# A change to a kernel

A Trainium2 kernel in raw Bass. Each change is traced through the code before it is run; then its result is given, and at the end why.

## The inputs

From the reference program:

~~~python
D_MODEL = 1024
BATCH = 1
SEQ = 1024
DEPTH = 1
DEC_BATCH = 8
DEC_SEQ = 1
PAST_LEN = 4096
PAGE_SIZE = 128
ATTN_WIDTH = D_MODEL // 2
POOL_WIDTH = D_MODEL - ATTN_WIDTH
N_HEADS = 8
HEAD_DIM = ATTN_WIDTH // N_HEADS
POOL_WINDOWS = (2, 4, 8, 16)
N_POOL_GROUPS = len(POOL_WINDOWS)
POOL_GROUP_DIM = POOL_WIDTH // N_POOL_GROUPS
POOL_STATE_LEN = max(POOL_WINDOWS) - 1
D_FF = -(-8 * D_MODEL // 768) * 256
IN_COLS = 3 * ATTN_WIDTH + N_HEADS + POOL_WIDTH
QBLOCK = 128
DEEPNORM_ALPHA = (2.0 * DEPTH) ** 0.25
DEEPNORM_BETA = (8.0 * DEPTH) ** -0.25
LN_EPS = 1e-5
NEG_INF = -1e30
kernel_name = "hymba_fox_poolformer_deepnorm_step"
~~~

The reference program's inputs, by name, type and shape:

~~~text
x_prompt: float32 [1, 1024, 1024]
x_sample: float32 [8, 1, 1024]
cache_k: float32 [1, 320, 128, 8, 64]
cache_v: float32 [1, 320, 128, 8, 64]
cache_logf: float32 [1, 320, 128, 8]
state_pool: float32 [1, 8, 15, 512]
page_table: int32 [8, 32]
w_in: float32 [1, 1024, 2056]
b_f: float32 [1, 8]
w_pool: float32 [1, 4, 128, 128]
pool_scale: float32 [1, 512]
w_o: float32 [1, 1024, 1024]
ln1_g: float32 [1, 1024]
ln1_b: float32 [1, 1024]
w_gate: float32 [1, 1024, 2816]
w_up: float32 [1, 1024, 2816]
w_down: float32 [1, 2816, 1024]
ln2_g: float32 [1, 1024]
ln2_b: float32 [1, 1024]
~~~

## The kernel

This version passes the check below. Parts that the changes do not touch are left out, as marked.

~~~python
from contextlib import ExitStack
import numpy as np
import concourse.bass as bass
from concourse import mybir
F32 = mybir.dt.float32
F32R = mybir.dt.float32r
I32 = mybir.dt.int32
U32 = mybir.dt.uint32
ALU = mybir.AluOpType
ACT = mybir.ActivationFunctionType
AX = mybir.AxisListType
P = 128
D = 1024
KC = D // P
ROWS = 1024
RT = ROWS // P
NB = 8
H = 8
HD = 64
AW = H * HD
PAIRS = H // 2
STEPS = 2 * RT
GROUPS = 4
STATE = 15
NPAGE = 32
CH = 4
NCH = NPAGE // CH
KP = 2
# ... lines 29 to 35 stand in the diff
FT = DFF // P
SCALE = HD ** -0.5
ALPHA = 2.0 ** 0.25
EPS = 1e-5
NEG = -1e30
HALF = 512
NWT = 3 * PAIRS + GROUPS
WS = 3
OC = 4
OCW = D // OC
XW = ROWS + NB
TH = XW // 3
LASTW = TH - NB
TBANKS = (2, 3, 7)
TILES = list(range(3 * PAIRS)) + [3 * PAIRS + g for g in reversed(range(GROUPS))]
CATORDER = (0, 1, 2, 7, 6, 5, 3, 4)
SLOTS = PAIRS * STEPS
def product_steps():
    share = [RT + 4 - s % RT for s in range(STEPS) for _ in range(2)]
    chunks, last = {}, {}
    for p in range(PAIRS):
        positions = range(3 * p + 3, 3 * p + 6) if p + 1 < PAIRS else range(3 * PAIRS, NWT)
        steps = [(n, m, k) for n in positions for m in range(3) for k in range(KC)]
        at = 0
        for c in range(2 * STEPS):
            to = len(steps) * sum(share[:c + 1]) // sum(share)
            chunks[p, c] = steps[at:to]
            for n, m, k in steps[at:to]:
                last[n] = STEPS * p + c // 2
            at = to
    return chunks, last
CHUNKS, LASTSLOT = product_steps()
ENTRY = {n + WS: x for n, x in LASTSLOT.items() if n + WS < NWT}
MIXSLOT = {STEPS * (PAIRS - 1) + 8: 3, STEPS * (PAIRS - 1) + 11: 2, STEPS * (PAIRS - 1) + 14: 1}
PAIR = 2
NPAIR = FT // PAIR
def segments():
    order = [("G", 0)]
    for j in range(NPAIR):
        order += [("U", 2 * j), ("G", 2 * j + 1), ("U", 2 * j + 1)]
        order += [("G", 2 * j + 2)] if j + 1 < NPAIR else []
        order += [("D", j)]
    begin, end, u = {}, {}, 0
    for seg in order:
        begin[seg] = u
        u += 2 * RT if seg[0] == "D" else KC
        end[seg] = u
    return order, begin, end, u
SEGS, BEGIN, END, UNITS = segments()
END["G", 0] = BEGIN["U", 0] + KC // 2
HRT = RT // 2
OUTPUT = [(i, c) for c in range(OC) for i in range(HRT)]
OUTPUT += [(i, c) for c in (1, 3) for i in range(HRT, RT)] + [(i, c) for i in range(HRT, RT) for c in (2, 0)]
OCHUNK = (0, 1, 2, 3, 0)
OINDEX = {ic: n for n, ic in enumerate(OUTPUT)}
# ... lines 91 to 97 stand in the diff
OWN, COLUMNS, MAXIMUM, KEEP, HEADMAX = WIN - 5, WIN - 3, WIN - 2, WIN - 2, WIN - 1
LATE = NB * NKP - EARLY
KMUL = tuple(2 + ((NB - 1) * WIN - 18) * n // (LATE - 1) for n in range(LATE))
KRED = tuple(u + 3 for u in KMUL)
Q_LOAD = tuple(KMUL[NKP * n + NKP - 1] + 1 for n in range(NB - NE))
ROWMAX, G_LOAD = WIN - 9, WIN - 6
ESLOTS = [x for x in range(8, 48) if x % STEPS not in (0, 1, 11, 12, 13)]
EMUL = tuple(ESLOTS[n * len(ESLOTS) // EARLY] for n in range(EARLY))
ERED = tuple(x + 1 for x in EMUL)
TGROUPS = -(-FT // 4)
TS = 3
def sample_steps():
    order = []
    for g in range(TGROUPS):
        order += [("GU", g, r) for r in range(parts("GU", g))]
        order += [("D", g - 1, r) for r in range(parts("D", g - 1))] if g >= 1 else []
    order += [("D", TGROUPS - 1, r) for r in range(parts("D", TGROUPS - 1))]
    units = {step: TSTART + SPAN_S * n // (len(order) - 1) + 3 * (n >= parts("GU", 0)) for n, step in enumerate(order)}
    return units, [units["GU", g, parts("GU", g) - 1] + 2 for g in range(TGROUPS)]
def parts(kind, g):
    full = 4 * g + 4 <= FT
    return {"GU": (2, 4), "D": (1, 2)}[kind][full]
CSPAD = NB * WIN
MIX, RESID, SQRT1, SCALE1, FACTORS1, OFFSETS1 = (CSPAD + n for n in (2, 11, 12, 13, 14, 18))
TURN1, TURNED1, TSTART = (CSPAD + n for n in (20, 21, 22))
SPAN_S = BEGIN["D", NPAIR - 1] - 11 - TSTART
STEPS_S, SUMS = sample_steps()
STREAM = [("W", n, 0) for n in range(4)] + list(STEPS_S)
TINDEX = {step: n for n, step in enumerate(STREAM)}
SUNIT = {("W", n, 0): MIX + 2 * n for n in range(4)} | STEPS_S
NORM2 = BEGIN["D", NPAIR - 1] + 2
SAMPLE2 = max(SUNIT.values()) + 2
LNVEC2 = BEGIN["U", FT - 1] + 2
LAST = max(SAMPLE2 + 8, NORM2 + 2 * RT + 4)
def weight_order():
    order = [("G", 0, 0), ("U", 0, 0)]
    for j in range(NPAIR):
        f = 2 * j
        if j >= 1:
            order += [("U", f, END["U", f - 1])]
        order += [("G", f + 1, END["G", f]), ("D", f, END["D", j - 1] if j >= 1 else END["G", 0])]
        order += [("U", f + 1, END["U", f]), ("D", f + 1, END["U", f])]
# ... lines 140 to 152 left out
def build(nc, t):
    ctx = ExitStack()
    with ctx:
# ... lines 156 to 159 left out
        XH = sb("XH", [P, KC, XW], F32R)
        XL = sb("XL", [P, KC, XW], F32R)
        WR = sb("WR", [P, WS, D])
        WH = sb("WH", [P, WS, D], F32R)
        WL = sb("WL", [P, WS, D], F32R)
        R2 = sb("R2", [P, 6, D], F32R)
        ACC = sb("ACC", [P, RT, D])
        AR = sb("AR", [P, 10 * D + 16])
# ... lines 168 to 209 left out
        SC_d = nc.dram_tensor("SC_d", (NE, P, NPAGE * H), F32).ap()
        S = PSM[:, 0:2, :].rearrange("p a n -> p (a n)")
        def third(n, m):
            return PSM[:, TBANKS[(3 * n + m) % 3], 0:TH]
        def tile_slot(n):
            return (n + 2) % WS
# ... lines 216 to 229 left out
        def raw_weight(e):
            return (e + 2) % WS
        def weight_slot(kind, f):
            if kind == "D":
                return (WH[:, 2, :], WL[:, 2, :]) if f % 2 == 0 else (R2[:, 4, :], R2[:, 5, :])
            n = "GU".index(kind)
            return WH[:, n, :], WL[:, n, :]
        def weight_source(kind, f):
            return t["ffn"][f, "GUD".index(kind)]
# ... lines 239 to 250 left out
        VST = AR[:, 8 * D:9 * D]
        KN = AR[:, 9 * D:10 * D]
        VN = [ACC[:, 5, :], AR[:, 7 * D:8 * D]]
        QX = ACC[:, 6, :]
        KX = [ACC[:, 7, :], ACC[:, 4, :]]
# ... lines 256 to 260 left out
        scanmask = VN[1]
        cum = PR[:].rearrange("p t h -> p (t h)")[:, 0:P]
        SST = sc[:, 0:NWT * NB].rearrange("p (j b) -> p j b", b=NB)
        KE_SLOTS = [ACC[:, 2, :], ACC[:, 3, :], WR[:, 2, :], WR[:, 1, :]]
        EARLY_SCORES = [PR[:], PDN[:].rearrange("p a q n -> p (a q n)").rearrange("p (t h) -> p t h", h=H)]
        WIN_AT = (8 * D + 8, 9 * D + 16)
        SN = AR[0:NB, 2 * D:2 * D + NWT * P]
# ... lines 268 to 280 left out
        def raw_product(n, m):
            kind, p = n % 3, n // 3
            dst = ACC[:, TILES[n] - 3 * PAIRS + GROUPS, :] if n >= 3 * PAIRS else (QX, KX[p % 2], VST)[kind]
            return dst[:, m * TH:min((m + 1) * TH, ROWS)]
        KR = [AR[:, n * D:(n + 1) * D] for n in range(KS)]
        LATE_SCORES = AR[:, KS * D:(KS + 1) * D].rearrange("p (b t h) -> p b t h", b=4, t=NPAGE)
        def scores_of(b):
            return SC[:] if b < NE or b == NB - 1 else LATE_SCORES[:, b - NE]
# ... lines 289 to 304 left out
        order, torder = ["F"], ["F", ("kn", 0)]
        for x, p, s in slots():
            order += [("s", x)] if x < SLOTS else []
            torder += [("g", x - 4)] if x in (4, 5) else []
            torder += [("vn", p)] if s == 1 and p < PAIRS else []
            torder += [("ct", p - 1)] if s == 2 and p >= 1 else []
            torder += [("kn", p + 1)] if s == 11 and p + 1 < PAIRS else []
# ... lines 312 to 314 left out
        T = numbered(torder + [("ct", PAIRS - 1), ("sn", 0), ("sn", 1), "un"] + [("x1", i) for i in range(RT)])
# ... lines 316 to 319 left out
        def raw_slot(e):
            return e % WS if e < KC + 2 * WS else 0
# ... lines 322 to 325 left out
        xswf_ld, small_ld, raw_ld = sem("xswf_ld"), sem("small_ld"), [sem(f"raw_ld{n}") for n in range(WS)]
# ... lines 327 to 329 left out
        s_full, s_free, pt_full, pt_free, o_full, o_free = (
            sem(n) for n in ("s_full", "s_free", "pt_full", "pt_free", "o_full", "o_free"))
        tb_full, tb_free = sem("tb_full"), sem("tb_free")
# ... lines 333 to 339 left out
        kn_st, vn_st, e_done, inv_done = sem("kn_st"), sem("vn_st"), sem("e_done"), sem("inv_done")
        pads, u_win, u_tail, d_done = sem("pads"), sem("u_win"), sem("u_tail"), sem("d_done")
# ... lines 342 to 348 left out
        ffn_ld = [sem(f"ffn_ld{n}") for n in range(WS)]
# ... lines 350 to 369 left out
        def _(sp):
# ... lines 371 to 379 left out
            for dst, src in ((xs_raw, t["xsT"]), (wf_raw, t["wf"])):
                sp.dma_start(dst, src).then_inc(xswf_ld, 16)
            def entry(e):
                if e >= WS:
                    before = max(n for n in range(e) if raw_slot(n) == raw_slot(e))
                    sp.wait_ge(ent_lo, before + 1)
                if e == 1 or e > KC:
                    src = t["w_in"][TILES[0 if e == 1 else e - KC]]
                else:
                    src = t["xT"][:, max(0, e - 1), :]
                sp.dma_start(WR[:, raw_slot(e), :], src).then_inc(raw_ld[raw_slot(e)], 16)
            def row_bias(p, hh):
                sp.dma_start(NF[hh], negF_d[2 * p + hh:2 * p + hh + 1, :].to_broadcast([P, ROWS])).then_inc(nf_ld[hh], 16)
            for e in range(WS):
                entry(e)
            for dst, src in ((bfc[:], t["bf"]), (scanmask, t["scanmask"]), (cum, t["cum"]),
                             (ident[:], t["ident"]), (causal, t["causal"]), (psc[:], t["pscale"]),
                             (gumask[:], t["gumask"]), (page[:], t["page"]), (LNEW[:], t["newmask"]), (blkmask[:], t["blkmask"])):
                sp.dma_start(dst, src).then_inc(small_ld, 16)
            def query_weights(p):
                if p == 0:
                    sp.wait_ge(ent_lo, KC + WS + 1)
                elif p == 1:
                    sp.wait_ge(ent_lo, KC + 2 * WS)
# ... lines 404 to 420 left out
            for e in range(WS, KC + 2 * WS):
# ... lines 422 to 426 left out
            entry(KC + 2 * WS)
            query_weights(1)
            sp.wait_ge(cons_hi, 2)
            for dst, src in ((RC, t["rcnt"]), (SEL, t["sel"])):
                sp.dma_start(dst, src).then_inc(mix_ld, 16)
            query_weights(2)
            query_weights(3)
            for x, p, s in slots():
                if x == 6:
                    sp.wait_ge(tb_full, T["g", 1] + 1)
# ... lines 437 to 445 left out
                for n in range(2 * WS + 1, NWT):
                    if ENTRY[n - 1] + 2 == x:
# ... lines 448 to 454 left out
                for n in range(KE, EARLY):
                    if ERED[n - KE] == x:
# ... lines 457 to 461 left out
                if x == ERED[-1] + 1:
                    early_scores(NE - 1)
                    sp.wait_ge(k_mul, EARLY)
# ... lines 465 to 469 left out
            def keys(n):
                if n >= KS:
                    pages(EARLY + n, KR, n % KS, t["cache_k"], k_ld, k_red, EARLY + n - KS + 1)
                else:
                    pages(EARLY + n, KR, n, t["cache_k"], k_ld)
            def weight_tile(e):
                kind, f, _ = WORDER[e]
                if e >= WS:
                    sp.wait_ge(ffn_lo, e - WS + 1)
                sp.dma_start(WR[:, raw_weight(e), :], weight_source(kind, f)).then_inc(ffn_ld[raw_weight(e)], 16)
            sp.wait_ge(ent_lo, KC + NWT)
            sp.wait_ge(k_red, EARLY)
# ... lines 482 to 485 left out
            for i in range(HRT):
                if i == 2:
                    sp.wait_ge(tb_full, T["ct", PAIRS - 1] + 1)
                    sp.wait_ge(vn_st, 16 * PAIRS)
# ... lines 490 to 494 left out
            sp.wait_ge(tb_free, T["un"] + 1)
            queries(NE)
# ... lines 497 to 500 left out
            sp.wait_ge(sc_st, 16 * NE)
# ... lines 502 to 533 left out
            for u in range(LAST):
                b, o = divmod(u, WIN)
                for e in range(WS, len(WORDER)):
                    if WORDER[e - WS][2] + 3 == u:
# ... lines 538 to 540 left out
                if u == (NB - 1) * WIN + SUBTRACT + 3:
                    stream_tile(1)
                if u == (NB - 1) * WIN + VLOAD[-1]:
# ... lines 544 to 570 left out
                for c in range(2, NCH + 2):
                    n = b * NCH + c
                    if o == VLOAD[c - 2] and n < NB * NCH:
                        pages(n, VR, n % 2, t["cache_v"], v_ld, v_used, n - 1)
                for n in range(NE + 1, NB):
                    if u == Q_LOAD[n - NE - 1]:
                        queries(n)
                if o == SUBTRACT + 2 and b + 1 < NE:
                    sp.wait_ge(m_sub, 2 * b + 2)
                    sp.dma_start(sc, SC_d[b + 1]).then_inc(sc_ld, 16)
                if o == G_LOAD and b + 2 < NB:
                    sp.wait_ge(m_max, b + 2)
                    sp.dma_start(GB[:].rearrange("p t h -> p (t h)"), G_d[b + 2]).then_inc(gb_ld, 16)
            sp.wait_ge(e_y, 1)
            sp.dma_start(t["y_s"], xs2).then_inc(e_st, 16)
            for i in range(RT):
                if i + 1 < RT:
                    sp.wait_ge(n2_b, i + 1)
                else:
                    sp.wait_ge(n2_last, 1)
                sp.dma_start(t["y_p"][i * P:(i + 1) * P, :], ACC[:, i, :]).then_inc(y_st, 16)
            sp.wait_ge(y_st, 16 * RT)
            sp.wait_ge(e_st, 16)
            sp.wait_ge(misc_st, 16 * 4)
            sp.wait_ge(sn_st, 16 * 3)
            sp.wait_ge(kn_st, 16 * PAIRS)
            sp.wait_ge(vn_st, 16 * PAIRS)
        @block.gpsimd
        def _(pool):
            link = Chain(pool, pool_chain)
            for tile, value in ((ones, 1.0), (PN, 0.0)):
                pool.memset(tile[:], value).then_inc(consts, 1)
            pool.memset(eps[:], EPS).then_inc(consts, 1)
            pool.dma_start(page_row[:], t["page_row"]).then_inc(idx_ld, 16)
            pool.wait_ge(idx_ld, 16)
            for m in range(2):
                pool.indirect_dma_start(LF[:, m, :], None, t["logf"],
                                        bass.IndirectOffsetOnAxis(ap=page_row[:, m:m + 1].bitcast(U32), axis=0)
                                        ).then_inc(logf_ld, 16)
            pool.dma_start(t["p_s"][:, 0:STATE - 1, :], t["state3"][:, 1:STATE, :]).then_inc(misc_st, 16)
            pool.wait_ge(f_done, 2)
            pool.dma_start(negF_d, fnf[:, 0:ROWS]).then_inc(negF_st, 16)
# ... lines 613 to 623 stand in the diff
                    pool.wait_ge(ke_ld[n % KE], 16 * KP * (n // KE + 1))
                    keys = KE_SLOTS[n % KE]
                else:
                    m = n - EARLY
                    pool.wait_ge(k_ld[m % KS], 16 * KP * (m // KS + 1))
                    keys = KR[m % KS]
                if c == 0:
                    pool.wait_ge(qb_ld, 16 * (b + 1))
# ... lines 632 to 647 stand in the diff
                    pool.wait_ge(conv_lo, 6 * (p + 1) + 3)
                for n in range(2 * WS, NWT):
                    if ENTRY[n] + 2 == x and x < ESLOTS[-1]:
                        pool.wait_ge(ent_lo, KC + n + 1)
                for n in range(EARLY):
# ... lines 653 to 658 stand in the diff
            for g in reversed(range(GROUPS)):
                n = NWT - 1 - g
                pool.wait_ge(pt_free, 3 * n + 3)
                if g + 1 < GROUPS:
                    pool.wait_ge(s_full, U["w", g + 1] + 1)
                u = ACC[:, GROUPS + g, :]
                pool.tensor_copy(UT[:, g, 0:STATE], u[:, ROWS - STATE:]).then_inc(u_tail, 1)
                at = WIN_AT[0]
                link(pool.tensor_copy(AR[:, at:at + 1], u[:, 0:1]))
                ins = pool.tensor_tensor(AR[:, at + 1:at + ROWS], u[:, 1:], u[:, 0:ROWS - 1], ALU.add)
                for n in range(1, g + 1):
                    link(ins)
                    src, dst = WIN_AT[(n + 1) % 2], WIN_AT[n % 2]
                    ins = pool.tensor_tensor(AR[:, dst:dst + ROWS], AR[:, src:src + ROWS],
                                             AR[:, src - 2 ** n:src + ROWS - 2 ** n], ALU.add)
                ins.then_inc(u_win, 1)
            pool.wait_ge(tb_free, T["un"] + 1)
            pool.dma_start(t["p_p"], UN).then_inc(misc_st, 16)
            pool.wait_ge(tb_free, T["sn", 1] + 1)
            qkv = SN[:, 0:3 * PAIRS * P].rearrange("b (p c n) -> b c p n", p=PAIRS, c=3)
            for c, dst in ((1, t["k_s"]), (2, t["v_s"])):
                pool.dma_start(dst.rearrange("b (p n) -> b p n", p=PAIRS), qkv[:, c]).then_inc(sn_st, 16)
            pool.dma_start(t["p_s"][:, STATE - 1, :], SN[:, 3 * PAIRS * P:]).then_inc(sn_st, 16)
            def rest(e):
                kind, f, _ = WORDER[e]
                hi, lo = weight_slot(kind, f)
                pool.wait_ge(ffn_hi, e + 1)
                pool.tensor_tensor(lo, WR[:, raw_weight(e), :], hi.bitcast(F32), ALU.subtract).then_inc(ffn_lo, 1)
            pool.wait_ge(sc_st, 16 * NE)
            for tile, value in ((PND, 0.0), (PD, 1.0)):
                pool.memset(tile, value).then_inc(consts, 1)
            for e in range(2):
                rest(e)
            pool.wait_ge(n1_b, RT)
            pool.memset(VS, 0.0).then_inc(vs_zero, 1)
            for u in range(UNITS):
                for e in range(2, len(WORDER)):
                    if WORDER[e][2] + 1 == u:
                        rest(e)
                if u in KMUL:
                    multiply(EARLY + KMUL.index(u))
# ... lines 700 to 705 left out
        def _(act):
            def entry_hi(e):
                act.wait_ge(raw_ld[raw_slot(e)], raw_count(e))
                if e == 1 or e > KC:
                    n = 0 if e == 1 else e - KC
                    if n >= WS:
                        act.wait_ge(pt_full, 3 * (n - WS) + 3)
                    dst = WH[:, tile_slot(n), :]
                else:
                    dst = XH[:, max(0, e - 1), 0:ROWS]
                act.copy(dst, WR[:, raw_slot(e), :]).then_inc(ent_hi, 1)
            def keep(n, m):
                act.wait_ge(pt_full, 3 * n + m + 1)
                if n == 0:
                    act.wait_ge(small_lo, 2)
                elif 3 <= n < 3 * PAIRS:
                    kind, p = n % 3, n // 3
                    if kind == 0:
                        act.wait_ge(conv_lo, 6 * (p - 1) + 4)
                    elif kind == 2:
                        act.wait_ge(tb_full, T["vn", p - 1] + 1)
                    elif p >= 2:
                        act.wait_ge(conv_lo, 6 * (p - 2) + 6)
                        act.wait_ge(tb_full, T["kn", p - 2] + 1)
                elif n >= 3 * PAIRS:
                    g = TILES[n] - 3 * PAIRS
                    if g == 0:
                        act.wait_ge(tb_full, T["kn", PAIRS - 1] + 1)
                    act.wait_ge(conv_lo, 6 * (PAIRS - 1) + (6 if g == 0 else 4) if g in (0, 2) else 6 * (PAIRS - 1))
                    if g == 1:
                        act.wait_ge(ob_full, O["pv", SLOTS - STEPS - 1] + 1)
                        act.wait_ge(vn_st, 16 * (PAIRS - 1))
                if m < 2:
                    act.copy(raw_product(n, m), third(n, m)).then_inc(pt_free, 1)
                else:
                    act.copy(SST[:, TILES[n], :], third(n, m)[:, LASTW:])
                    act.copy(raw_product(n, m), third(n, m)[:, 0:LASTW]).then_inc(pt_free, 1)
            def query_hi(p, hh):
                a = slice(64 * hh, 64 * hh + 64)
                act.wait_ge(pt_free, 9 * p + 3)
                if p >= 1:
                    act.wait_ge(s_full, U["s", STEPS * (p - 1) + RT * hh + RT - 1] + 1)
                act.copy(R2[a, 3 * hh, :], QX[a, :]).then_inc(conv_hi, 1)
            def key_hi(p, hh, n):
                a, b = slice(64 * hh, 64 * hh + 64), slice(64 - 64 * hh, 128 - 64 * hh)
                act.wait_ge(pt_free, 9 * p + 6)
# ... lines 752 to 762 stand in the diff
                    act.wait_ge(g_st, 16 * NB)
                elif p == 2:
                    act.wait_ge(k_red, EARLY)
                act.copy(ACC[:, p, :], TB).then_inc(tb_free, 1)
            def output_hi(m):
                act.wait_ge(wo_ld, 16 * (m + 1))
                if m == 0:
                    act.wait_ge(pt_full, 3 * (NWT - 1))
                elif m < 3:
                    act.wait_ge(pt_full, 3 * NWT)
                    act.wait_ge(s_full, U["s", SLOTS - 1] + 1)
                else:
                    act.wait_ge(o_full, OINDEX[(HRT - 1, 0) if m == 3 else (RT - 1, 1)] + 1)
                hi = (WH[:, 0:2, :], R2[:, 0:2, :], R2[:, 4:6, :], WH[:, 0:2, :], R2[:, 0:2, :])[m]
                act.copy(hi, WR[:, 0:2, :]).then_inc(wo_hi, 1)
            def cat_rows_hi(half, k):
                act.wait_ge(pt_full, 3 * NWT)
                if k < PAIRS:
                    act.wait_ge(tb_free, T["ct", k] + 1)
                else:
                    act.wait_ge(s_free, U["w", k - GROUPS] + 1)
                hc = slice(half * HALF, (half + 1) * HALF)
                act.copy(XH[:, k, hc], ACC[:, k, hc]).then_inc(cat_hi, 1)
            act.wait_ge(xswf_ld, 32)
            act.copy(XH[:, :, ROWS:], xs_raw.rearrange("p (k n) -> p k n", k=KC)).then_inc(small_hi, 1)
            act.copy(wfH[:].rearrange("p k n -> p (k n)"), wf_raw).then_inc(small_hi, 1)
            for e in range(KC + WS):
                entry_hi(e)
            act.wait_ge(small_ld, 16 * 10)
            act.copy(identR[:], ident[:]).then_inc(cons_hi, 1)
            act.copy(causalR[:], causal).then_inc(cons_hi, 1)
            for m in range(3):
                keep(0, m)
            act.wait_ge(f_z, 1)
            act.activation(fb, fa, ACT.Exp, scale=-1.0).then_inc(f_t, 1)
            query_hi(0, 0)
            act.wait_ge(f_u, 1)
            act.activation(fa, fnf, ACT.Ln).then_inc(f_l, 1)
            for m in range(3):
                keep(1, m)
            key_hi(0, 0, 0)
            key_hi(0, 0, 1)
            query_hi(0, 1)
            key_hi(0, 1, 0)
            key_hi(0, 1, 1)
            entry_hi(KC + WS)
            for m in range(3):
                keep(2, m)
            key_rows(0)
            entry_hi(KC + WS + 1)
            entry_hi(KC + WS + 2)
            for x, p, s in slots():
                if x < SLOTS:
                    w = (x % RT + 1) * P
                    act.wait_ge(s_free, U["s", x] + 1)
                    act.activation(L[x % 2][:, 0:w], L[x % 2][:, 0:w], ACT.Exp, scale=-1.0,
                                   bias=negm[:, x % 2:x % 2 + 1], accum_out=rsum[:, x % 2:x % 2 + 1]
# ... lines 820 to 825 stand in the diff
                    for n, m, k in CHUNKS[p, 2 * s]:
                        if k == KC - 1:
                            keep(n, m)
                v = x - 1
                if 0 <= v < SLOTS and v % 2:
                    w = (v % RT + 1) * P
                    act.wait_ge(tb_full, T["t", v] + 1)
                    if v >= 2:
                        act.wait_ge(ob_full, O["pv", v - 2] + 1)
                    act.copy(PT[1][:, 0:w], TB[:, 0:w]).then_inc(tb_free, 1)
                if x < SLOTS:
                    for n, m, k in CHUNKS[p, 2 * s + 1]:
                        if k == KC - 1:
                            keep(n, m)
                if s == 10 and p + 1 < PAIRS:
                    query_hi(p + 1, 0)
                if s in (11, 12) and p + 1 < PAIRS:
                    key_hi(p + 1, 0, s - 11)
                if s == 15 and p + 1 < PAIRS:
                    query_hi(p + 1, 1)
                if s == 0 and 1 <= p < PAIRS:
                    key_hi(p, 1, 0)
                    key_hi(p, 1, 1)
                for n in range(2 * WS, NWT):
                    if ENTRY[n] == x:
                        entry_hi(KC + n)
                if x == SLOTS - 3:
                    output_hi(0)
            for k in CATORDER[:3]:
                cat_rows_hi(0, k)
            keep_pair(PAIRS - 1)
            for k in CATORDER[3:]:
                cat_rows_hi(0, k)
            output_hi(1)
            for k in CATORDER:
                cat_rows_hi(1, k)
            output_hi(2)
            def tile_hi(e):
                kind, f, _ = WORDER[e]
                act.wait_ge(ffn_ld[raw_weight(e)], 16 * (e // WS + 1))
                if e < 2:
                    act.wait_ge(o_full, OINDEX[RT - 1, 3] + 1)
# ... lines 868 to 879 left out
            def rows_hi(v):
                act.wait_ge(tb_full, T["x1", v] + 1)
# ... lines 882 to 947 left out
            for u in range(LAST):
                b, o = divmod(u, WIN)
# ... lines 950 to 978 left out
        def _(pe):
# ... lines 980 to 983 left out
            def claim_tb(n):
                if n >= 1:
                    pe.wait_ge(tb_free, n)
# ... lines 987 to 1007 left out
            def turn(src, n=RT):
                for i in range(n):
                    ins = pe.transpose(TB[:, i * P:(i + 1) * P], src(i), ident[:])
# ... lines 1011 to 1032 left out
            claim_tb(T["kn", 0])
# ... lines 1034 to 1052 left out
            def weighted_values(v):
# ... lines 1054 to 1056 left out
                pe.wait_ge(tb_free, T["t", v] + 1)
                pe.wait_ge(tb_free, T["vn", p] + 1)
                for kt in range(i + 1):
                    ins = pe.matmul(ob[:, 0:HD], PT[v % 2][:, kt * P:(kt + 1) * P],
                                    VN[p % 2][:, kt * P + hh * HD:kt * P + hh * HD + HD],
                                    start=(kt == 0), stop=(kt == i))
                ins.then_inc(ob_full, 1)
            def turn_pair(p):
                claim_tb(T["ct", p])
# ... lines 1066 to 1084 left out
            for x, p, s in slots():
# ... lines 1086 to 1095 left out
                if x in (4, 5):
                    pe.wait_ge(ob_free, O["c"] + 1)
                    claim_tb(T["g", x - 4])
                    turn(lambda h: LS[:, x - 4, h * P:(h + 1) * P]).then_inc(tb_full, 1)
                if s == 1 and p < PAIRS:
                    claim_tb(T["vn", p])
# ... lines 1102 to 1105 left out
                if s == 11 and p + 1 < PAIRS:
                    claim_tb(T["kn", p + 1])
# ... lines 1108 to 1113 left out
                if 0 <= v < SLOTS:
                    claim_tb(T["t", v])
# ... lines 1116 to 1124 left out
            def turn_sample(m):
                pe.wait_ge(pt_free, 3 * NWT)
                claim_tb(T["sn", m])
# ... lines 1128 to 1138 left out
            claim_tb(T["un"])
# ... lines 1140 to 1150 left out
            def rows_turn(v):
                claim_tb(T["x1", v])
# ... lines 1153 to 1186 left out
            def first_unit(u):
# ... lines 1188 to 1191 left out
                if n == 0:
                    pe.wait_ge(tb_free, T["x1", HRT * (half + 1) - 1] + 1)
# ... lines 1194 to 1204 left out
            def product_unit(kind, f, k):
                hi, lo = weight_slot(kind, f)
                bank, x = (0, 2)["GU".index(kind)], (XH, XL)
# ... lines 1208 to 1262 left out
            def decode(u):
                b, o = divmod(u, WIN)
# ... lines 1265 to 1268 left out
                elif o in VALUES:
                    c = VALUES.index(o)
# ... lines 1271 to 1317 left out
            def sample(u):
                if u in SUMS:
                    sample_sum(SUMS.index(u))
# ... lines 1321 to 1328 left out
            for seg in SEGS:
                kind, x = seg
                for n in range(2 * RT if kind == "D" else KC):
                    u = BEGIN[seg] + n
                    if u < NB * WIN:
# ... lines 1334 to 1346 left out
        def _(dve):
            link = Chain(dve, dve_chain)
            def entry_lo(e):
                dve.wait_ge(ent_hi, e + 1)
                if e == 1 or e > KC:
                    n = 0 if e == 1 else e - KC
                    hi, lo = WH[:, tile_slot(n), :], WL[:, tile_slot(n), :]
                else:
                    hi, lo = (part[:, max(0, e - 1), 0:ROWS] for part in (XH, XL))
                dve.tensor_tensor(lo, WR[:, raw_slot(e), :], hi.bitcast(F32), ALU.subtract).then_inc(ent_lo, 1)
            def query_lo(p, hh):
                a, b = slice(64 * hh, 64 * hh + 64), slice(64 - 64 * hh, 128 - 64 * hh)
                dve.wait_ge(conv_hi, 6 * p + 3 * hh + 1)
                dve.tensor_tensor(R2[b, 3 * hh, :], QX[a, :], R2[a, 3 * hh, :].bitcast(F32), ALU.subtract
                                  ).then_inc(conv_lo, 1)
            def key_lo(p, hh, n):
                a, b = slice(64 * hh, 64 * hh + 64), slice(64 - 64 * hh, 128 - 64 * hh)
                dve.wait_ge(conv_hi, 6 * p + 3 * hh + 2)
                dve.tensor_tensor(R2[(a, b)[n], 3 * hh + 2, :], KX[p % 2][a, :], R2[a, 3 * hh + 1, :].bitcast(F32),
                                  ALU.subtract).then_inc(conv_lo, 1)
            def reduce_keys(n):
                b, c = divmod(n, NKP)
                dve.wait_ge(k_mul, n + 1)
                if n < EARLY:
                    if c == 0 and b >= 2:
                        dve.wait_ge(sc_st, 16 * (b - 1))
                    keys, out = KE_SLOTS[n % KE], EARLY_SCORES[b % 2]
                else:
                    if n == EARLY:
                        dve.wait_ge(sn_st, 16 * 3)
                    if n == (NB - 1) * NKP:
                        dve.wait_ge(m_sub, 2 * NE)
                    keys, out = KR[(n - EARLY) % KS], scores_of(b)
                dve.tensor_reduce(out[:, c * KP:(c + 1) * KP, :].rearrange("p j h -> p (j h)"),
                                  keys.rearrange("p (a n) -> p a n", n=HD), AX.X, ALU.add).then_inc(k_red, 1)
# ... lines 1382 to 1407 left out
            def keep_sample(m):
                dve.wait_ge(tb_full, T["sn", m] + 1)
                dve.tensor_copy(SN[:, m * D:(m + 1) * D], TB[0:NB, :]).then_inc(tb_free, 1)
# ... lines 1411 to 1415 left out
            for e in range(KC + WS):
                entry_lo(e)
            dve.wait_ge(small_ld, 16 * 10)
            link(dve.memset(fone, 1.0))
            dve.wait_ge(s_full, U["F"] + 1)
            dve.wait_ge(tb_full, T["F"] + 1)
            for m, bank in enumerate((0, 1, 4)):
                ins = dve.tensor_scalar(fz[:, m * TH:(m + 1) * TH], PSM[0:H, bank, 0:TH], bfc[:], None, ALU.add)
                ins.then_inc(tb_free if m == 2 else s_free if m == 1 else dve_chain, 1)
            link.n += 1
            dve.wait_ge(dve_chain, link.n)
            dve.wait_ge(s_free, 1)
            dve.wait_ge(tb_free, 1)
            dve.scalar_tensor_tensor(out=fa, in0=fz, scalar=-1.0, in1=fz, op0=ALU.mult, op1=ALU.max).then_inc(f_z, 1)
            dve.wait_ge(f_t, 1)
            dve.tensor_scalar(fnf, fb, 1.0, None, ALU.add).then_inc(f_u, 1)
            query_lo(0, 0)
            dve.wait_ge(f_l, 1)
            link(dve.tensor_scalar(fnf, fnf, -1.0, None, ALU.add))
            link(dve.tensor_tensor(fnf, fb, fnf, ALU.subtract))
            link(dve.tensor_tensor(fa, fa, fnf, ALU.add))
            link(dve.tensor_single_scalar(fz, fz, 0.0, ALU.min))
            dve.tensor_tensor(fz, fz, fa, ALU.subtract).then_inc(f_done, 1)
            dve.wait_ge(f_done, 1)
            link(dve.tensor_tensor_scan(fnf[:, 0:ROWS], fone, fz[:, 0:ROWS], 0.0, ALU.mult, ALU.subtract))
            dve.tensor_scalar(fnf[:, 0:ROWS], fnf[:, 0:ROWS], 1.0 / SCALE, None, ALU.mult).then_inc(f_done, 1)
            key_lo(0, 0, 0)
            key_lo(0, 0, 1)
            dve.wait_ge(ob_full, O["ft"] + 1)
            dve.wait_ge(small_lo, 2)
            link(dve.tensor_copy(f_rows.rearrange("p i h -> p (i h)"), OB[:, 0:RT * H]))
            dve.tensor_copy(f_new[:], OB[0:NB, RT * H:(RT + 1) * H]).then_inc(ob_free, 1)
            query_lo(0, 1)
            key_lo(0, 1, 0)
            key_lo(0, 1, 1)
            for n in range(WS):
                entry_lo(KC + WS + n)
            for x, p, s in slots():
                if x < SLOTS:
                    hh, i = s // RT, s % RT
                    w = (i + 1) * P
                    dve.wait_ge(s_full, U["s", x] + 1)
                    if i == 0:
                        dve.wait_ge(nf_ld[hh], 16 * (p + 1))
                    if x >= 2:
# ... lines 1461 to 1466 stand in the diff
                if x in (3, 5):
                    m = (x - 3) // 2
                    dve.wait_ge(ob_full, O["q", m] + 1)
                    dve.tensor_copy(QB[0:NB, 2 * m * P:(2 * m + 2) * P], OB[0:NB, 0:2 * P]).then_inc(ob_free, 1)
                if x == 2:
                    dve.wait_ge(suf_scan, 2)
                    dve.wait_ge(ob_full, O["c"] + 1)
                    for m in range(2):
                        ls = LS[:, m, :].rearrange("p (h k) -> p h k", h=H)
                        tot = OB[:, m * H:(m + 1) * H].rearrange("p (h o) -> p h o", o=1).to_broadcast([P, H, P])
                        ins = dve.tensor_tensor(ls, tot, ls, ALU.subtract)
                    ins.then_inc(ob_free, 1)
                if x in (4, 5):
                    m = x - 4
                    dve.wait_ge(tb_full, T["g", m] + 1)
                    dve.tensor_copy(GT[:, m, :].rearrange("p (r h) -> p r h", h=H),
                                    TB.rearrange("p (h r) -> p r h", h=H)).then_inc(tb_free, 1)
                if s == 1 and p < PAIRS:
                    dve.wait_ge(tb_full, T["vn", p] + 1)
                    if p >= 2:
                        dve.wait_ge(vn_st, 16 * (p - 1))
                    dve.tensor_copy(VN[p % 2], TB).then_inc(tb_free, 1)
                v = x - 1
                if 0 <= v < SLOTS:
                    if v % 2 == 0:
                        w = (v % RT + 1) * P
                        dve.wait_ge(tb_full, T["t", v] + 1)
                        if v >= 2:
                            dve.wait_ge(ob_full, O["pv", v - 2] + 1)
                        dve.tensor_copy(PT[0][:, 0:w], TB[:, 0:w]).then_inc(tb_free, 1)
                    dve.wait_ge(e_done, v + 1)
# ... lines 1498 to 1503 stand in the diff
                if v >= 0:
                    q, r = divmod(v, STEPS)
                    hh, i = r // RT, r % RT
                    dve.wait_ge(ob_full, O["pv", v] + 1)
                    dve.wait_ge(inv_done, v + 1)
                    if r == 0 and q >= 1:
                        dve.wait_ge(tb_full, T["ct", q - 1] + 1)
                    dve.tensor_scalar(AO[:, i * P + hh * HD:i * P + hh * HD + HD], OB[:, 0:HD],
                                      rinv[:, v % 2:v % 2 + 1], None, ALU.mult).then_inc(ob_free, 1)
                if x < 2:
                    dve.wait_ge(logf_ld, 32)
# ... lines 1515 to 1535 stand in the diff
                    output_lo(0)
            def output(n):
                i, c = OUTPUT[n]
                dve.wait_ge(o_full, n + 1)
                cols = slice(c * OCW, (c + 1) * OCW)
                dve.scalar_tensor_tensor(out=ACC[:, i, cols], in0=(XR if i < HRT else ACC)[:, i, cols], scalar=ALPHA,
                                         in1=output_bank(n), op0=ALU.mult, op1=ALU.add).then_inc(o_free, 1)
            def statistics(i, rows, src, done):
                for half in range(2):
                    ins = dve.bn_stats(st[0:rows, half, :], src[:, half * HALF:(half + 1) * HALF])
                link(ins)
                link(dve.bn_aggr(mv[0:rows, i, :], st[0:rows, :, :].rearrange("p a n -> p (a n)")))
                dve.tensor_scalar(sd[0:rows, i, 1:2], mv[0:rows, i, 1:2], EPS, None, ALU.add).then_inc(done, 1)
            def inverse(i, rows, done):
                link(dve.reciprocal(rs[0:rows, i, 0:1], sd[0:rows, i, 0:1]))
                dve.scalar_tensor_tensor(out=rs[0:rows, i, 1:2], in0=mv[0:rows, i, 0:1], scalar=-1.0,
                                         in1=rs[0:rows, i, 0:1], op0=ALU.mult, op1=ALU.mult).then_inc(done, 1)
            def half_statistics(i, half):
                return dve.bn_stats(st[:, half, :], ACC[:, i, half * HALF:(half + 1) * HALF])
            def row_scale(i):
                link(dve.bn_aggr(mv[:, i, :], st[:].rearrange("p a n -> p (a n)")))
                dve.tensor_scalar(sd[:, i, 1:2], mv[:, i, 1:2], EPS, None, ALU.add).then_inc(n1_var, 1)
                if i == 0:
                    dve.wait_ge(ln1_ld, 32)
                link(dve.scalar_tensor_tensor(out=ACC[:, i, :], in0=ACC[:, i, :], scalar=mv[:, i, 0:1], in1=LG,
                                              op0=ALU.subtract, op1=ALU.mult))
            def row_shift(i):
                dve.wait_ge(n1_sd, i + 1)
                dve.reciprocal(rs[:, i, 0:1], sd[:, i, 0:1]).then_inc(n1_rs, 1)
                dve.wait_ge(n1_rs, i + 1)
                dve.scalar_tensor_tensor(out=ACC[:, i, :], in0=ACC[:, i, :], scalar=rs[:, i, 0:1], in1=LB,
                                         op0=ALU.mult, op1=ALU.add).then_inc(n1_b, 1)
            def rows_lo(v):
                cols = slice(v * P, (v + 1) * P)
                dve.wait_ge(x1_hi, v + 1)
                dve.tensor_tensor(XL[:, :, cols], TB.rearrange("p (k n) -> p k n", k=KC),
                                  XH[:, :, cols].bitcast(F32), ALU.subtract).then_inc(tb_free, 1)
            def row_maximum(b):
                score = scores_of(b)
                if b < NE:
                    dve.wait_ge(sc_ld, 16 * (b + 1))
                else:
# ... lines 1578 to 1594 left out
            def sample_inputs():
                dve.wait_ge(tb_free, T["sn", 1] + 1)
# ... lines 1597 to 1615 left out
            dve.wait_ge(tb_full, T["un"] + 1)
            dve.wait_ge(k_red, EARLY)
            dve.tensor_copy(UN, TB[0:STATE, 0:AW]).then_inc(tb_free, 1)
# ... lines 1619 to 1671 left out
            def sum_probabilities(b):
                dve.wait_ge(m_exp, b * 2 + 2)
                link(dve.tensor_reduce(psum_row[:], PR[:].rearrange("p t h -> p h t"), AX.X, ALU.add))
                for dst, src, rows in ((PD, psum_row, P), (PND, PN, NB)):
                    dve.tensor_copy(dst[0:rows, :, 0:H], src[0:rows, :].rearrange("p (o h) -> p o h", o=1
# ... lines 1677 to 1706 left out
            def decode(u):
                b, o = divmod(u, WIN)
# ... lines 1709 to 1725 left out
                if u in KRED:
                    reduce_keys(EARLY + KRED.index(u))
# ... lines 1728 to 1782 left out
            for u in range(LAST):
# ... lines 1784 to 1794 left out
                if u < NB * WIN:
# ... lines 1796 to 1798 left out
                if u == (NB - 2) * WIN + ROWMAX + 2:
                    link(dve.memset(CSP, 0.0))
                if u == (NB - 1) * WIN + SUBTRACT + 2:
# ... lines 1802 to 1836 left out
def kernel(x_prompt, x_sample, cache_k, cache_v, cache_logf, state_pool, page_table, w_in, b_f, w_pool, pool_scale,
# ... lines 1838 to 1855 left out
        for n, (kind, g, r) in enumerate(STREAM):
# ... lines 1857 to 1888 left out
    ins = {
        "xT": chunked(x.T), "xsT": chunked(xs.T).reshape(P, -1), "x": x, "xs": xs,
        "w_in": tiles(pair_order, P), "wf": chunked(wf).reshape(P, -1), "bf": arr["b_f"].reshape(H, 1),
        "w_pool": arr["w_pool"][0].transpose(1, 0, 2), "pscale": arr["pool_scale"].reshape(GROUPS, P).T,
# ... lines 1893 to 1897 left out
        "page": table.reshape(1, -1), "page_row": table.reshape(2, P).T,
# ... lines 1899 to 1904 left out
    outs = {"y_p": (ROWS, D), "y_s": (NB, D), "k_p": (ROWS, AW), "v_p": (ROWS, AW), "f_p": (ROWS, H), "p_p": (STATE, AW),
# ... lines 1906 to 1915 left out
    return (r["y_p"].reshape(1, ROWS, D), r["y_s"].reshape(NB, 1, D),
            r["k_p"].reshape(1, 1, ROWS, H, HD), r["v_p"].reshape(1, 1, ROWS, H, HD), r["f_p"].reshape(1, 1, ROWS, H),
            r["p_p"].reshape(1, 1, STATE, AW), r["k_s"].reshape(1, NB, 1, H, HD), r["v_s"].reshape(1, NB, 1, H, HD),
            r["f_s"].reshape(1, NB, 1, H), r["p_s"].reshape(1, NB, STATE, AW))
~~~

## The check

Each version is built for the chip and then run in the instruction-level simulator with its race detector on. The run must end, and the outputs must be finite and agree with the reference within bounds. A version can fail by a data race, a semaphore race, a deadlock, NaN or inf, wrong values, a read of memory that it has not written, or a refusal by the build. The simulator fills memory that was never written with NaN and refuses most reads of bytes that still belong to an earlier tile. The race detector takes semaphore waits and drains, with what follows from them, as order. Queue order serves between TensorE's matmuls and transposes, except in the row-tile case below; on another engine it does not order a compute instruction's write after an earlier compute instruction's read, whatever the distance. It also counts as data races, when nothing orders them, two engines on one PSUM bank and 32-partition quadrant, reads included; two matmuls from different row tiles of one tiling mode into one bank and quadrant; and two Pool instructions in which different Q7 cores both read or both write the same 16 partitions, the cores being counted from each operand's start partition. A wait on an engine's compute instruction covers its earlier compute instructions. Most reads of SBUF or PSUM bytes last written under another tensor's name are refused, padding included.

## Change 1, to the kernel above

~~~diff
--- before.py
+++ after.py
@@ -29,7 +29,7 @@
 NKP = NPAGE // KP
 KS = 3
 KE = 4
-NE = 3
+NE = 4
 EARLY = NE * NKP
 POOL_PAGES = 320
 DFF = 2816
@@ -91,7 +91,7 @@
 ROWEND = {max(OINDEX[i, c] for c in range(OC)): i for i in range(RT)}
 TURN = {18: 0, 19: 1, 21: 2, 22: 3, 29: 4}
 TURN_U = {0: 5, 4: 6, 8: 7}
-WIN = 48
+WIN = 46
 SPREAD, SUBTRACT, EXPONENT, SUM, DENOM, INVERT = 1, 2, 3, 5, 11, 12
 VALUES = tuple(9 + (WIN - 16) * c // (NCH - 1) for c in range(NCH))
 VLOAD = tuple(o + 1 for o in VALUES)
@@ -613,11 +613,6 @@
             pool.wait_ge(ob_free, O["ft"] + 1)
             pool.dma_start(t["f_p"].rearrange("(i p) h -> p i h", p=P), f_rows).then_inc(misc_st, 16)
             pool.dma_start(t["f_s"], f_new[:]).then_inc(misc_st, 16)
-            def store_rows(kind, p):
-                pool.wait_ge(tb_free, T[kind, p] + 1)
-                src, dst, stored = (KN, t["k_p"], kn_st) if kind == "kn" else (VN[p % 2], t["v_p"], vn_st)
-                pool.dma_start(dst[:, p * P:(p + 1) * P].rearrange("(i q) n -> q i n", q=P),
-                               src.rearrange("q (i n) -> q i n", i=RT)).then_inc(stored, 16)
             def multiply(n):
                 b, c = divmod(n, NKP)
                 if n < EARLY:
@@ -632,16 +627,11 @@
                 keys = keys.rearrange("p (j n) -> p j n", j=KP)
                 pool.tensor_tensor(keys, keys, QB[:].rearrange("p (o n) -> p o n", o=1).to_broadcast([P, KP, AW]),
                                    ALU.mult).then_inc(k_mul, 1)
-            store_rows("kn", 0)
             for x, p, s in slots():
                 if x == 6:
                     pool.wait_ge(tb_free, T["g", 1] + 1)
                     for b in range(NB):
                         pool.dma_start(G_d[b], GT[:, b // 4, (b % 4) * NPAGE * H:(b % 4 + 1) * NPAGE * H]).then_inc(g_st, 16)
-                if s == 3 and p < PAIRS:
-                    store_rows("vn", p)
-                if s == 13 and p + 1 < PAIRS:
-                    store_rows("kn", p + 1)
                 if s == 2 and 1 <= p < PAIRS - 1:
                     pool.wait_ge(conv_lo, 6 * p + 6)
                 if s == 14 and p + 1 < PAIRS - 1:
@@ -653,6 +643,7 @@
                     if EMUL[n] == x:
                         multiply(n)
             pool.wait_ge(kn_st, 16 * PAIRS)
+            pool.wait_ge(tb_free, T["vn", PAIRS - 1] + 1)
             for at in WIN_AT:
                 pool.memset(AR[:, at - 8:at], 0.0).then_inc(pads, 1)
             pool.wait_ge(pads, 2)
@@ -752,11 +743,17 @@
                 if p >= 1:
                     act.wait_ge(s_full, U["s", STEPS * (p - 1) + RT * hh + RT - 1] + 1)
                 act.copy(R2[(a, b)[n], 3 * hh + 1, :], KX[p % 2][a, :]).then_inc(conv_hi, 1)
+            def store_rows(kind, p):
+                act.wait_ge(tb_free, T[kind, p] + 1)
+                src, dst, stored = (KN, t["k_p"], kn_st) if kind == "kn" else (VN[p % 2], t["v_p"], vn_st)
+                act.dma_start(dst[:, p * P:(p + 1) * P].rearrange("(i q) n -> q i n", q=P),
+                              src.rearrange("q (i n) -> q i n", i=RT)).then_inc(stored, 16)
             def key_rows(p):
                 act.wait_ge(tb_full, T["kn", p] + 1)
                 if p >= 1:
                     act.wait_ge(kn_st, 16 * p)
                 act.copy(KN, TB).then_inc(tb_free, 1)
+                store_rows("kn", p)
             def keep_pair(p):
                 act.wait_ge(tb_full, T["ct", p] + 1)
                 if p == 0:
@@ -820,6 +817,8 @@
                                    ).then_inc(e_done, 1)
                 if s == 2 and p >= 1:
                     keep_pair(p - 1)
+                if s == 3 and p < PAIRS:
+                    store_rows("vn", p)
                 if s == 11 and p + 1 < PAIRS:
                     key_rows(p + 1)
                 if x < SLOTS:
@@ -1461,6 +1460,18 @@
                         dve.wait_ge(tb_full, T["t", x - 2] + 1)
                     dve.tensor_tensor_reduce(L[x % 2][:, 0:w], S[:, 0:w], NF[hh][:, 0:w], -SCALE, 3e38,
                                              ALU.add, ALU.min, negm[:, x % 2:x % 2 + 1]).then_inc(s_free, 1)
+                if s == 11 and p + 1 < PAIRS:
+                    query_lo(p + 1, 0)
+                if s in (12, 13) and p + 1 < PAIRS:
+                    key_lo(p + 1, 0, s - 12)
+                if s == 0 and 1 <= p < PAIRS:
+                    query_lo(p, 1)
+                if s == 1 and 1 <= p < PAIRS:
+                    key_lo(p, 1, 0)
+                    key_lo(p, 1, 1)
+                for n in range(2 * WS, NWT):
+                    if ENTRY[n] + 1 == x:
+                        entry_lo(KC + n)
                 for n in range(EARLY):
                     if ERED[n] == x and EMUL.index(EMUL[n]) == n:
                         reduce_keys(n)
@@ -1498,6 +1509,9 @@
                     if v >= 2:
                         dve.wait_ge(ob_free, O["pv", v - 2] + 1)
                     dve.reciprocal(rinv[:, v % 2:v % 2 + 1], rsum[:, v % 2:v % 2 + 1]).then_inc(inv_done, 1)
+                for n in range(EARLY):
+                    if ERED[n] == x and EMUL.index(EMUL[n]) != n:
+                        reduce_keys(n)
                 if x in MIXSLOT:
                     mixer_output(MIXSLOT[x])
                 v = x - 2
@@ -1515,21 +1529,6 @@
                     link(dve.tensor_tensor_scan(LS[:, x, :], scanmask, LF[:, x, :], 0.0, ALU.mult, ALU.add))
                     dve.tensor_copy(suftot[:, x, :], LS[:, x, :].rearrange("p (h k) -> p h k", h=H)[:, :, P - 1]
                                     ).then_inc(suf_scan, 1)
-                if s == 11 and p + 1 < PAIRS:
-                    query_lo(p + 1, 0)
-                if s in (12, 13) and p + 1 < PAIRS:
-                    key_lo(p + 1, 0, s - 12)
-                if s == 0 and 1 <= p < PAIRS:
-                    query_lo(p, 1)
-                if s == 1 and 1 <= p < PAIRS:
-                    key_lo(p, 1, 0)
-                    key_lo(p, 1, 1)
-                for n in range(2 * WS, NWT):
-                    if ENTRY[n] + 1 == x:
-                        entry_lo(KC + n)
-                for n in range(EARLY):
-                    if ERED[n] == x and EMUL.index(EMUL[n]) != n:
-                        reduce_keys(n)
                 if x + 1 in MIXSLOT:
                     mixer_input(MIXSLOT[x + 1])
                 if x == SLOTS - 2:
~~~

### Trace

**Step 1. Inventory.**
- `NE` 3→4: `EARLY`, `EMUL`/`ERED`, `LATE`, `KMUL`/`KRED`, `Q_LOAD`, `SC_d`, the scores buffers.
- `WIN` 48→46: the decode offsets, `CSPAD`, `TSTART`, `SPAN_S`.
- Pool: `store_rows` and its calls go, including its waits on `tb_free` for each `kn` and `vn`. One `tb_free` wait is added before the pads.
- ACT: `store_rows` arrives, called from `key_rows` and at `s == 3`. Touches `KN`, `VN`, `kn_st`, `vn_st`.
- DVE: `query_lo`, `key_lo`, `entry_lo` move to just after the min reduce. The second group of `reduce_keys` moves to before the mixer and the `AO` scaling.

**Step 2. Early schedule.** `ESLOTS` has 5 + 11 + 11 = 27 entries. `EARLY` = 64, so `EMUL[n] = ESLOTS[27n//64]`. First n=0→8, n=15 and n=16 both index 6, n=31 and n=32 both index 13, last n=63→index 26 = 47. Some slots now hold three products. `EMUL.index(EMUL[n]) == n` selects the first and `!= n` both others, so all 64 are reduced once, ascending. SP handles page n at `ERED[n-KE] == x`. Four products exceed three per slot, so `ERED[n-4] <= EMUL[n]`: four `KE_SLOTS` suffice.

**Step 3. Batch boundary inside one slot.** Does `multiply(16)`, needing `qb_ld` ≥ 32, block something its own load needs? The query load must follow `k_mul` 16. `multiply(15)` needs page 15, reused after reduction 11, so it can complete alone. With 48 products the boundary fell on a slot edge (16·27/48 = 9); now it does not. If SP first waited for reduction 16 and only then loaded query 1, there would be a cycle. Those SP lines are left out, so this stays open.

**Step 4. Score buffers.** `EARLY_SCORES[b % 2]`: batch 2 waits `sc_st` 16, batch 3 waits 32, so the tenant two batches back is stored. `SC_d` is sized by `NE`. Pool's `PND`/`PD` memsets wait `sc_st` 64, covering batch 3 in `PDN`. `LATE_SCORES` is indexed `b-NE`, 0..2 of 4. ACT's write of `ACC[:, 2, :]` in `keep_pair(2)` waits `k_red` 64; the last reduction is in slot 48 and this copy in slot 50, so the wait can be met.

**Step 5. Late schedule.** `LATE` = 64, `KMUL` = 2 + 304n//63: 2, 6, …, 306; `KRED` ends at 309. Batch 7's `ROWMAX` would be at 6·46+37 = 313, later. Batch 4 finishes at 77 against 175. Batch 7 writes `SC` from unit 2+231+3 = 236 after `m_sub` 8; batch 3's subtract is at 140. Batch 3's `sc` load is at 2·46+4 = 96, before its maximum near 129. `queries(NE)` is the fifth query load, matching `qb_ld` 80 for `multiply(64)`. Product spacing grows from about 4.0 to 4.8 units.

**Step 6. Decode window.** `VALUES` = 9,13,17,21,26,30,34,39; the minimum gap is still 4, and `VLOAD[-1]` = 40 = `G_LOAD`, as 42 = 42 before. 39 lies below `OWN` 41. `TSTART` = 368+22 = 390, `BEGIN["D", 10]` = 512, `SPAN_S` = 111 over 32 gaps: at least 3 units apart, with `SUMS` at +2. The stream ends at 504, inside 528 units. No dictionary key collides.

**Step 7. Key rows on ACT.** Its copy increments `tb_free`, then ACT waits `T["kn", p] + 1` before the DMA. PE claims `TB` in order, so that count contains this copy and nothing later; the DMA reads complete data. The next `key_rows` waits `kn_st` 16p. An increment on ACT from its own earlier instruction cannot block it.

**Step 8. Value rows on ACT.** At s=3 ACT waits `tb_free T["vn", p] + 1`. DVE copies at s=1, and the order in `torder` puts `vn` before later turns, including `ct`, which ACT has just copied at s=2. DVE at p≥2 waits `vn_st` 16(p−1) before overwriting `VN[p % 2]`. `keep` with g=1 waits `vn_st` 48: stores 0, 1, 2 were issued at slots 3, 19, 35, before it on this queue, so ACT does not wait for a DMA it has yet to issue. Could several stores in flight meet a lower wait? The same overlap existed on Pool's queue, so the concurrency has not grown. The Trainium skill's DMA page warns that such sharing can be met by mixed increments; the printed lines do not make it newly reachable. Fp32 HBM stores without cast are legal from ACT, which that page lists as HWDGE.

**Step 9. Waits lost on Pool.** The pads write `AR` at 8D..8D+8, inside `VST`, and at 9D+8.., inside `KN`. `VST` is read by PE's turn of `vn` 3; the old order came from `store_rows("vn", 3)`. The added `pool.wait_ge(tb_free, T["vn", PAIRS - 1] + 1)` restores it. `KN` is covered by `kn_st` 64. `multiply` gets its order from `ke_ld` and `qb_ld`, and the `GT` store waits `T["g", 1] + 1`. `VN[1]` at 7D is outside the windows.

**Step 10. DVE moves, for a cycle.** At s=11 DVE now waits for `query_hi` at ACT's s=10. ACT there needs `T["t", 9]`, whose predecessor DVE freed in slot 9, and `pv` 7. At s=12 it needs ACT's slot 11 with `key_rows`; `kn` precedes `t` 10 and follows `t` 9, freed by ACT. At s=1 it needs ACT's slot 0, whose `PT[1]` copy needs `t` 16p−1, behind a DVE copy of slot 16p−1. `keep` of the next query tile first falls in slot 1 (9 of 72 steps) and needs `conv_lo` 6p+4 from DVE's slot 0. `entry_lo` in slot `ENTRY+1` needs ACT's slot `ENTRY`, whose `pt_full` falls in that slot. All edges point to earlier DVE slots. The R2 overwrites stay behind `s_full` through `conv_hi`; `conv_lo` order is unchanged.

**Step 11. DVE reductions.** The second group waits for products of slot x−1. Pool's waits there (`conv_lo`, `ent_lo` at +2) need DVE's earlier slots, apart from the open point of step 3. Reducing before the `AO` scaling blocks nothing Pool needs, for Pool has no `ob_free` wait in this loop.

**Step 12. Weighing.** No printed line yields a race or stale read. The leading risk is the shared batch slot of step 3, which would be a deadlock. The riskiest new access is the pad memset over `VST`, closed by the added `tb_free` wait. A pass is the forecast.

Verdict before the run: it passes the check (chance of passing: 72 in 100).

### Result

The version passed the check. It also gave the right result on a Trainium2 chip.

## Why change 1 passed

A near version failed with a data race:

~~~text
RaceCondition: Single-core race (core 0)
WRITE(AR) without proper synchronization with prior op WRITE(AR) which is Activation instruction #170, but this WRITE is only synchronized with Activation instructions through #168.
Prior Instruction I-8726 : ACT TensorCopy wait:S[tb_full]>=42 out=[dt.float32@AR_set+8192:[[10256, 128], [1, 344]]] in=[dt.float32@PSM_set+1024:[[4096, 128], [1, 344]]]  update:S[pt_free]++1
Current Instruction I-7991 :  PL Memset wait:S[kn_st]>=64 out=[dt.float32@AR_set+8192:[[10256, 128], [1, 8]]] mode=Const constant=0  update:S[pads]++1
~~~

From that version to this one:

~~~diff
--- before.py
+++ after.py
@@ -644,4 +644,5 @@
                         multiply(n)
             pool.wait_ge(kn_st, 16 * PAIRS)
+            pool.wait_ge(tb_free, T["vn", PAIRS - 1] + 1)
             for at in WIN_AT:
                 pool.memset(AR[:, at - 8:at], 0.0).then_inc(pads, 1)
~~~

The pass hinges on the Pool memsets of `AR[:, at - 8:at]`. The first starts at column 8·1024 = 8192, which is `VST`. ACT writes that area in `keep` for each value tile, and PE reads it in the `vn` turn.

Before the change, Pool's `store_rows("vn", 3)` waited on `tb_free` for `T["vn", 3] + 1`, so Pool had followed the last value tile. Moving the stores to ACT removed that wait. `kn_st` at 64 reaches only as far as the last key store, issued in slot 43.

The near version lacks the added line, and its message shows the gap. The copy writes 344 columns at `AR` 8192 and increments `pt_free`. Its `tb_full>=42` matches `T["vn", 2] + 1`, so it is likely `keep(11, 0)`. The memset waits only on `S[kn_st]>=64`, ordered through ACT #168, while the copy is #170.

The added `pool.wait_ge(tb_free, T["vn", PAIRS - 1] + 1)` waits for DVE's copy out of `TB`. That copy follows PE's turn of `VST`, which follows ACT's writes, so both the write and the read are covered.

The rule, from the check and the message, is that a wait covers an engine's instructions only up to the one it proves complete.

The trace in hindsight. The forecast was right. Step 9 decided it: it found the wait lost with `store_rows("vn", 3)`, placed the pads inside `VST` and `KN`, and closed the case with the line whose absence fails in the near version. It named PE's read; the message names ACT's write, and the same wait orders both.



Step 3 rested on left-out query-load lines. The pass settles that the shared slot of batches 0 and 1 does not deadlock. Step 8 left several `vn` stores in flight on one semaphore. That was so before the change too, and one clean chip run does not prove that mixed increments cannot meet the wait of 48.

To carry over. When DMA issues move to another engine, list every wait that left the old queue with them and find later writes there that relied on it. A remaining semaphore, here `kn_st`, may prove only an earlier point of the producer's stream.
